# A change to a kernel

A Trainium2 kernel in raw Bass. Each change is traced through the code before it is run; then its result is given, and at the end why.

## The inputs

From the reference program:

~~~python
D_MODEL = 1024
BATCH = 1
SEQ = 1024
DEPTH = 2
CHUNK = 64
HEAD_DIM = 64
ROT_DIM = HEAD_DIM // 4
ROPE_THETA = 500000.0
NORM_EPS = 1e-5
A_HEADS = (D_MODEL // 2) // HEAD_DIM
A_KV_HEADS = max(1, A_HEADS // 4)
WINDOW = 128
WINDOW_CHUNKS = WINDOW // CHUNK
B_HEADS = 4
B_DV = (D_MODEL // 2) // B_HEADS
B_DQK = B_DV // 2
CONV_K = 4
C_HEADS = D_MODEL // HEAD_DIM
C_KV_HEADS = max(1, C_HEADS // 4)
IDX_HEADS = 8
IDX_DIM = 64
TOPK_MAX = 256
QBLOCK = 128
D_FF = 4 * D_MODEL
N_EVEN = (DEPTH + 1) // 2
N_ODD = DEPTH // 2
EVEN_SPLITS = (A_HEADS * HEAD_DIM, A_KV_HEADS * HEAD_DIM, A_KV_HEADS * HEAD_DIM,
               2 * B_HEADS * B_DQK, B_HEADS * B_DV, B_HEADS * B_DV, B_HEADS, B_HEADS)
EVEN_IN = sum(EVEN_SPLITS)
EVEN_OUT = A_HEADS * HEAD_DIM + B_HEADS * B_DV
ODD_SPLITS = (C_HEADS * HEAD_DIM, C_KV_HEADS * HEAD_DIM, C_KV_HEADS * HEAD_DIM,
              IDX_HEADS * IDX_DIM, IDX_DIM, IDX_HEADS)
ODD_IN = sum(ODD_SPLITS)
def setup_inputs(seed: int = 0) -> dict:
    key = jax.random.key(seed)
    ks = jax.random.split(key, 20)
    def nrm(k, shape, scale):
        return jax.random.normal(k, shape, jnp.float32) * scale
    x = nrm(ks[0], (BATCH, SEQ, D_MODEL), 1.0)
    pos0 = jax.random.randint(ks[1], (BATCH, 1), 0, 64, dtype=jnp.int32) * CHUNK
    positions = (pos0 + jnp.arange(SEQ, dtype=jnp.int32)[None, :]).astype(jnp.int32)
    norm_mix = 1.0 + nrm(ks[2], (DEPTH, D_MODEL), 0.05)
    even_w_in = nrm(ks[3], (N_EVEN, D_MODEL, EVEN_IN), D_MODEL ** -0.5)
    even_sinks = nrm(ks[4], (N_EVEN, A_HEADS), 0.5)
    even_conv_w = nrm(ks[5], (N_EVEN, CONV_K, 2 * B_HEADS * B_DQK), CONV_K ** -0.5)
    even_conv_b = nrm(ks[6], (N_EVEN, 2 * B_HEADS * B_DQK), 0.02)
    even_bias_i = nrm(ks[7], (N_EVEN, B_HEADS), 0.1)
    even_bias_f = (jnp.broadcast_to(jnp.linspace(3.0, 6.0, B_HEADS, dtype=jnp.float32), (N_EVEN, B_HEADS))
                   + nrm(ks[8], (N_EVEN, B_HEADS), 0.1))
    even_w_out = nrm(ks[9], (N_EVEN, EVEN_OUT, D_MODEL), EVEN_OUT ** -0.5)
    odd_w_in = nrm(ks[10], (N_ODD, D_MODEL, ODD_IN), D_MODEL ** -0.5)
    odd_idx_k_norm = 1.0 + nrm(ks[11], (N_ODD, IDX_DIM), 0.05)
    odd_w_out = nrm(ks[12], (N_ODD, ODD_OUT, D_MODEL), ODD_OUT ** -0.5)
    norm_mlp = 1.0 + nrm(ks[13], (DEPTH, D_MODEL), 0.05)
    w_up = nrm(ks[14], (DEPTH, D_MODEL, D_FF), D_MODEL ** -0.5)
    w_down = nrm(ks[15], (DEPTH, D_FF, D_MODEL), D_FF ** -0.5)
    final_norm = 1.0 + nrm(ks[16], (D_MODEL,), 0.05)
    return {"x": x, "positions": positions, "norm_mix": norm_mix,
            "even_w_in": even_w_in, "even_sinks": even_sinks, "even_conv_w": even_conv_w,
            "even_conv_b": even_conv_b, "even_bias_i": even_bias_i, "even_bias_f": even_bias_f,
            "even_w_out": even_w_out, "odd_w_in": odd_w_in, "odd_idx_k_norm": odd_idx_k_norm,
            "odd_w_out": odd_w_out, "norm_mlp": norm_mlp, "w_up": w_up, "w_down": w_down,
            "final_norm": final_norm}
def setup_inputs(seed=0):
    import zlib
    import numpy as np
    out = dict(_drawn_inputs(seed))
    spreads = {}
    factors = {'even_sinks': 8.0, 'even_bias_i': 8.0, 'odd_idx_k_norm': 35.907, 'even_conv_b': 3.637}
    for name, (base, spread) in spreads.items():
        noise = np.random.default_rng([zlib.crc32(name.encode()), seed]).standard_normal(out[name].shape)
        drawn = base * np.exp(spread * noise) if base else spread * noise
        out[name] = jnp.asarray(drawn.astype(out[name].dtype))
    for name, factor in factors.items():
        out[name] = (out[name] * factor).astype(out[name].dtype)
    return out
~~~

## The kernel

This version passes the check below. Parts that the changes do not touch are left out, as marked.

~~~python
from contextlib import ExitStack
import numpy as np
import concourse.bass as bass
from concourse import mybir
F32 = mybir.dt.float32
F32R = mybir.dt.float32r
BF16 = mybir.dt.bfloat16
I32 = mybir.dt.int32
I16 = mybir.dt.int16
U16 = mybir.dt.uint16
ALU = mybir.AluOpType
ACT = mybir.ActivationFunctionType
AX = mybir.AxisListType
P = 128
D = 1024
SEQ = 1024
KC = D // P
RT = SEQ // P
# ... lines 19 to 25 left out
B_HEADS, B_DV, B_DK, CONV = 4, 128, 64, 4
# ... lines 27 to 31 left out
NB = 512
# ... lines 33 to 48 left out
        self.nc, self.at, self.end = nc, BASE + start, BASE + end
# ... lines 50 to 76 left out
def norm_transpose(nc, env, tag, g_dram, ahead, load_x=None, src=None):
    X, Thi, Tlo, ident = env["X"], env["Thi"], env["Tlo"], env["ident"]
    with ExitStack() as ctx:
# ... lines 80 to 87 left out
        ps = [ctx.enter_context(nc.psum_tensor(f"{tag}_ps{i}", [P, NB], F32)) for i in range(8)]
        x_in = [sem(f"x_in{r}") for r in range(RT)] if load_x is not None else None
        sums = [sem(f"sums{h}") for h in range(2)]
# ... lines 91 to 94 left out
        block = ctx.enter_context(nc.Block())
# ... lines 96 to 166 left out
def constants(nc, env):
    with ExitStack() as ctx:
        made = new_sem(nc, env, "const_made")
        ident = env["ident"]
        block = ctx.enter_context(nc.Block())
# ... lines 172 to 205 left out
def project(nc, env, tag, w, width, dest, add=False, cols=None, side=None, ahead=None):
# ... lines 207 to 209 left out
    with ExitStack() as ctx:
# ... lines 211 to 216 left out
        ps = [ctx.enter_context(nc.psum_tensor(f"{tag}_ps{i}", [P, NB], F32)) for i in range(RT)]
        hi_done, lo_done, used, summed, out_act, out_dve = map(
            sem, ("hi_done", "lo_done", "used", "summed", "out_act", "out_dve"))
        block = ctx.enter_context(nc.Block())
# ... lines 221 to 318 left out
def mlp(nc, env, tag, weights):
# ... lines 320 to 322 left out
    with ExitStack() as ctx:
# ... lines 324 to 334 left out
        psu = [ctx.enter_context(nc.psum_tensor(f"{tag}_psu{i}", [P, NB], F32)) for i in range(4)]
        psd = [ctx.enter_context(nc.psum_tensor(f"{tag}_psd{i}", [P, NB], F32)) for i in range(4)]
# ... lines 337 to 339 left out
        block = ctx.enter_context(nc.Block())
# ... lines 341 to 455 left out
def final_norm(nc, env, g_dram, out):
    X = env["X"]
    with ExitStack() as ctx:
# ... lines 459 to 465 left out
        sums = [sem(f"sums{h}") for h in range(2)]
        g_in, var, root, rstd, y_done, y_out = map(sem, ("g_in", "var", "root", "rstd", "y_done", "y_out"))
        block = ctx.enter_context(nc.Block())
# ... lines 469 to 500 left out
def rotary_tables(nc, env, positions):
# ... lines 502 to 509 left out
    with ExitStack() as ctx:
# ... lines 511 to 513 left out
        ang, mult, r, arg = (mem.take(f"rot_{n}", [P, RT, NF], F32) for n in ("ang", "mult", "r", "arg"))
        pos_in, made, r_done, arg_done, tables = (new_sem(nc, env, f"rot_{n}") for n in (
            "pos_in", "made", "r_done", "arg_done", "tables"))
        block = ctx.enter_context(nc.Block())
# ... lines 518 to 548 left out
def rotate(nc, eng, env, z, col, heads, tmp, done, base, tiles=range(RT)):
# ... lines 550 to 566 left out
class MlstmPrelude:
    def __init__(self, nc, env, t, mem):
        self.nc, self.Z, self.ident, self.t = nc, env["Z"], env["ident"], t
        H = B_HEADS
# ... lines 571 to 615 left out
        for n, row in enumerate((self.fr, self.ir)):
# ... lines 617 to 678 left out
def window_attention(nc, env, sinks, prelude, mem):
    Z, ident = env["Z"], env["ident"]
    KW = CHUNK + SEQ
    with ExitStack() as ctx:
# ... lines 683 to 694 left out
        ps_s = [ctx.enter_context(nc.psum_tensor(f"wa_ps_s{i}", [P, 4, P], F32)) for i in range(2)]
        ps_t = [ctx.enter_context(nc.psum_tensor(f"wa_ps_t{i}", [P, 4, P], F32)) for i in range(2)]
        ps_q = [ctx.enter_context(nc.psum_tensor(f"wa_ps_q{i}", [P, 4, P], F32)) for i in range(2)]
        ps_o = [ctx.enter_context(nc.psum_tensor(f"wa_ps_o{i}", [P, 8, HD], F32)) for i in range(2)]
        banks = [t[:, :, :].rearrange("p a b -> p (a b)") for t in ps_s + ps_q + ps_t + ps_o]
        (sink_in, rotated, vs_zero, vs_in, k_zero, k_turned, kT_done, q_turned, qT_done, scored, masked, maxed,
         shifted, expd, sunk, summed, inverted, p_turned, pT_done, mixed, written) = map(sem, (
             "sink_in", "rotated", "vs_zero", "vs_in", "k_zero", "k_turned", "kT_done", "q_turned", "qT_done",
             "scored", "masked", "maxed", "shifted", "expd", "sunk", "summed", "inverted", "p_turned", "pT_done",
             "mixed", "written"))
        block = ctx.enter_context(nc.Block())
# ... lines 706 to 717 left out
        def _(dve):
# ... lines 719 to 721 left out
            def finish(i):
# ... lines 723 to 725 left out
                nc.vector.tensor_tensor(Z[:, i, 0:NB].rearrange("p (c a d) -> p c a d", c=4, a=2),
                                        ps_o[i % 2][:, :, :].rearrange("p (c a) d -> p c a d", a=2), rinv,
                                        ALU.mult).then_inc(written, 1)
            for i in range(RT):
                dve.wait_ge(scored, i + 1)
                if i == 0:
                    for a in range(2):
                        nc.vector.memset(ps_s[a][0:CHUNK, :, 0:CHUNK], -1e30).then_inc(masked, 1)
                    dve.wait_ge(masked, 2)
                for a in range(2):
                    nc.vector.tensor_reduce(mx[:, i, a, :], ps_s[a][:, :, :], AX.X, ALU.max).then_inc(maxed, 1)
# ... lines 737 to 742 left out
                for a in range(2):
                    nc.vector.tensor_tensor(prob[:, i % 2, a, :, :], ps_s[a][:, :, :],
# ... lines 745 to 778 left out
                act.wait_ge(shifted, 3 * i + 3)
                nc.scalar.activation(esink[:, i, :, :], esink[:, i, :, :], ACT.Exp).then_inc(sunk, 1)
                if i == 1:
                    prelude.scalar_gates(act)
                if i == 5:
                    prelude.scalar_sigmoids(act)
                if i + 2 < RT:
                    queries(i + 2)
                if i >= 2:
                    act.wait_ge(mixed, i - 1)
                for a in range(2):
                    act.wait_ge(p_turned, 2 * i + a + 1)
                    nc.scalar.activation(probT[:, i % 2, 4 * a:4 * a + 4, :], ps_t[a][:, :, :], ACT.Copy).then_inc(pT_done, 1)
        @block.tensor
        def _(pe):
            prelude.tensor(pe, banks)
            pe.wait_ge(rotated, 6)
            for g in range(A_KV):
                for half in range(2):
                    if g:
                        pe.wait_ge(kT_done, half + 1)
                    for r in range(4):
                        last = turn_twice(nc, ps_t[half][:, r, :], Z[:, 4 * half + r, EK + g * HD:EK + (g + 1) * HD], ident)
                    last.then_inc(k_turned, 1)
            def queries(i):
                if i >= 2:
                    pe.wait_ge(qT_done, i - 1)
                for c in range(4):
                    last = nc.tensor.transpose(ps_q[i % 2][:, c, :], Z[:, i, c * P:(c + 1) * P], ident[:, :])
                last.then_inc(q_turned, 1)
            def scores(i):
                pe.wait_ge(qT_done, i + 1)
                if i:
                    pe.wait_ge(shifted, 3 * i - 1)
                for c in range(4):
                    for a in range(2):
                        g = (2 * c + a) // 4
                        rows = slice(a * CHUNK, (a + 1) * CHUNK)
                        for u in range(2):
                            at = i * P + u * CHUNK
                            last = nc.tensor.matmul(ps_s[a][u * CHUNK:(u + 1) * CHUNK, c, :],
                                                    qT[rows, i % 2, c, u * CHUNK:(u + 1) * CHUNK],
                                                    kT[rows, g, at:at + P], start=True, stop=True)
                last.then_inc(scored, 1)
            def turn(i):
                for a in range(2):
                    pe.wait_ge(expd, 2 * i + a + 1)
                    if i:
                        pe.wait_ge(pT_done, 2 * i - 1 + a)
                    for c in range(4):
                        last = nc.tensor.transpose(ps_t[a][:, c, :], prob[:, i % 2, a, c, :], ident[:, :])
                    last.then_inc(p_turned, 1)
            def mix(i):
                pe.wait_ge(pT_done, 2 * i + 2)
                if i >= 2:
                    pe.wait_ge(written, i - 1)
                for u in range(2):
                    for a in range(2):
                        for c in range(4):
                            h = 2 * c + a
                            g = h // 4
                            v = Z[:, i, EV + g * HD:EV + (g + 1) * HD] if u else vs[:, i, g * HD:(g + 1) * HD]
                            last = nc.tensor.matmul(ps_o[i % 2][u * CHUNK:(u + 1) * CHUNK, h, :],
                                                    probT[:, i % 2, 4 * a + c, u * CHUNK:(u + 1) * CHUNK], v,
                                                    start=True, stop=True)
                last.then_inc(mixed, 1)
            queries(0)
            queries(1)
            pe.wait_ge(kT_done, 4)
            pe.wait_ge(k_zero, 1)
            pe.wait_ge(vs_zero, 1)
            pe.wait_ge(vs_in, 32)
            for i in range(RT):
                scores(i)
                if i + 2 < RT:
                    queries(i + 2)
                if i:
                    mix(i - 1)
                turn(i)
            mix(RT - 1)
# ... lines 859 to 865 stand in the diff
        qk, fr, ir, br = prelude.qk, prelude.fr, prelude.ir, prelude.br
        va = mem.take("ml_va", [P, RT, H, B_DV + 1], F32)
        E = mem.take("ml_E", [P, 2, H, P], F32)
        Wt = mem.take("ml_W", [P, 2, H, P], F32)
        dg = mem.take("ml_dg", [P, H, P], F32)
        late = mem.take("ml_late", [P, P], F32)
        sel = mem.take("ml_sel", [H, H, P], F32)
        last_row = mem.take("ml_last_row", [P, P], F32)
        nat = mem.take("ml_nat", [P, 3, RT, H], F32)
        total = mem.take("ml_total", [P, RT, H], F32)
# ... lines 876 to 883 stand in the diff
         dg_done, e_done, s_done, w_done, mixed, den_abs, den_max, den_inv, written) = map(sem, (
             "consts", "back", "back_done", "tot_mm", "tot_done", "G_done", "emn_sum",
             "emn_done", "va_done", "a_bc", "dg_done", "e_done", "s_done", "w_done", "mixed", "den_abs", "den_max",
             "den_inv", "written"))
        block = ctx.enter_context(nc.Block())
        pairs = [(i, j) for i in range(RT) for j in range(i + 1)]
        @block.gpsimd
        def _(pool):
            nc.gpsimd.memset(sel[:, :, :], 0.0).then_inc(consts, 1)
            nc.gpsimd.memset(last_row[:, :], 0.0).then_inc(consts, 1)
            nc.gpsimd.memset(late[:, :], 0.0).then_inc(consts, 1)
            pool.wait_ge(consts, 3)
            nc.gpsimd.affine_select(out=sel[:, :, :], in_=sel[:, :, :], compare_op=ALU.not_equal, fill=1.0, base=0,
                                    pattern=[[-1, H], [0, P]], channel_multiplier=1).then_inc(consts, 1)
            nc.gpsimd.affine_select(out=last_row[:, :], in_=last_row[:, :], compare_op=ALU.not_equal, fill=1.0,
                                    base=1 - P, pattern=[[0, P]], channel_multiplier=1).then_inc(consts, 1)
            nc.gpsimd.affine_select(out=late[:, :], in_=late[:, :], compare_op=ALU.is_ge, fill=1e30, base=0,
                                    pattern=[[1, P]], channel_multiplier=-1).then_inc(consts, 1)
            nc.gpsimd.memset(va[:, :, :, B_DV:B_DV + 1], 1.0).then_inc(va_done, 1)
            for r in range(RT):
                nc.gpsimd.tensor_copy(va[:, r, :, 0:B_DV],
                                      Z[:, r, EBV:EBV + H * B_DV].rearrange("p (h d) -> p h d", h=H)).then_inc(va_done, 1)
        @block.scalar
        def _(act):
            act.wait_ge(back, 1)
            nc.scalar.activation(nat[:, :, :, :], ps_x[:, 0:3 * RT * H].rearrange("p (a r h) -> p a r h", a=3, r=RT),
                                 ACT.Copy).then_inc(back_done, 1)
            act.wait_ge(emn_sum, 1)
            nc.scalar.activation(emn[:, :, :], emn[:, :, :], ACT.Exp, scale=-1.0).then_inc(emn_done, 1)
            act.wait_ge(G_done, 2 * RT - 1)
            for n, (i, j) in enumerate(pairs):
                if j == 0:
                    act.wait_ge(dg_done, i + 1)
                if n >= 2:
                    act.wait_ge(w_done, n - 1)
                for a in range(2):
                    for c in range(2):
                        h = 2 * c + a
                        src = dg[:, h, :] if j == i else ps_a[:, h, :]
                        nc.scalar.activation(E[:, n % 2, 2 * a + c, :], src, ACT.Exp, scale=-1.0,
                                             bias=G[:, i, j, h:h + 1]).then_inc(e_done, 1)
        @block.vector
        def _(dve):
            dve.wait_ge(back_done, 1)
            nc.vector.tensor_tensor(emn[:, :, :], nat[:, 1, :, :], nat[:, 2, :, :], ALU.add).then_inc(emn_sum, 1)
            dve.wait_ge(tot_mm, 1)
            nc.vector.tensor_copy(total[:, :, :], ps_x[:, P:P + RT * H].rearrange("p (r h) -> p r h", h=H)).then_inc(tot_done, 1)
            dve.wait_ge(tot_done, 1)
            for i in range(RT):
                if i:
                    dve.wait_ge(G_done, 2 * i - 1)
                    nc.vector.tensor_tensor(G[:, i, 0:i, :], G[:, i - 1, 0:i, :],
                                            spread(total[:, i - 1, :].unsqueeze(1), [P, i, H]), ALU.add).then_inc(G_done, 1)
                nc.vector.tensor_copy(G[:, i, i, :], nat[:, 0, i, :]).then_inc(G_done, 1)
            dve.wait_ge(consts, 6)
            def diagonal(i):
                dve.wait_ge(a_bc, i + 1)
                if i:
                    dve.wait_ge(e_done, 4 * pairs.index((i - 1, i - 1)) + 4)
                nc.vector.tensor_tensor(dg[:, :, :], ps_a[:, :, :], spread(late[:, :].unsqueeze(1), [P, H, P]),
# ... lines 944 to 950 stand in the diff
                                               ALU.mult, ALU.max).then_inc(den_abs, 1)
                dve.wait_ge(den_abs, i + 1)
                nc.vector.tensor_tensor(d, num[:, :, :, B_DV], d, ALU.max).then_inc(den_max, 1)
                dve.wait_ge(den_max, i + 1)
                nc.vector.reciprocal(den[:, i, :], den[:, i, :]).then_inc(den_inv, 1)
                dve.wait_ge(den_inv, i + 1)
                for a in range(2):
                    for c in range(2):
                        h = 2 * c + a
                        o = Z[:, i, EBO + h * B_DV:EBO + (h + 1) * B_DV]
                        nc.vector.scalar_tensor_tensor(o, num[:, a, c, 0:B_DV], den[:, i, 2 * a + c:2 * a + c + 1], o,
                                                       ALU.mult, ALU.mult).then_inc(written, 1)
            for n, (i, j) in enumerate(pairs):
                if j == 0:
                    diagonal(i)
                dve.wait_ge(s_done, n + 1)
                dve.wait_ge(e_done, 4 * n + 4)
# ... lines 968 to 975 stand in the diff
        @block.tensor
        def _(pe):
            for n, row in enumerate((ir, br, fr)):
                for r in range(RT):
                    last = nc.tensor.transpose(ps_x[:, (n * RT + r) * H:(n * RT + r + 1) * H], row[:, r * P:(r + 1) * P],
                                               ident[0:H, 0:H])
            last.then_inc(back, 1)
            pe.wait_ge(back_done, 1)
            pe.wait_ge(consts, 6)
            nc.tensor.matmul(ps_x[:, P:P + RT * H], last_row[:, :], nat[:, 1, :, :], start=True, stop=True).then_inc(tot_mm, 1)
            def broadcast(i):
                if i:
                    pe.wait_ge(dg_done, i)
                if i > 1:
                    pe.wait_ge(e_done, 4 * pairs.index((i - 1, i - 1)))
                for h in range(H):
                    last = nc.tensor.matmul(ps_a[:, h, :], sel[:, h, :], fr[:, i * P:(i + 1) * P], start=True, stop=True)
                last.then_inc(a_bc, 1)
            def scores(n):
                i, j = pairs[n]
                if n >= 2:
                    pe.wait_ge(w_done, n - 1)
# ... lines 998 to 1004 stand in the diff
            def mix(n):
# ... lines 1006 to 1017 stand in the diff
            for n, (i, j) in enumerate(pairs):
                if j == 0:
                    broadcast(i)
                scores(n)
                if n:
                    mix(n - 1)
            mix(len(pairs) - 1)
def rotate_all(nc, eng, env, z, col, heads, tmp, done, base):
    v = z[:, :, col:col + heads * HD].rearrange("p r (h d) -> p r h d", d=HD)
    t1, t2 = v[:, :, :, 0:NF], v[:, :, :, NF:ROT]
    c = spread(env["cos"][:, :, :].unsqueeze(2), [P, RT, heads, NF])
    s = spread(env["sin"][:, :, :].unsqueeze(2), [P, RT, heads, NF])
    q = [tmp(j).rearrange("p r (h f) -> p r h f", f=NF) for j in range(4)]
    for j, (a, b) in enumerate(((t1, c), (t2, s), (t2, c), (t1, s))):
        eng.tensor_tensor(q[j], a, b, ALU.mult).then_inc(done, 1)
    eng.wait_ge(done, base + 4)
    eng.tensor_tensor(t1, q[0], q[1], ALU.subtract).then_inc(done, 1)
    eng.tensor_tensor(t2, q[2], q[3], ALU.add).then_inc(done, 1)
INDEX_COLS = ODD_IN - OIQ
ORDER = (0, 7, 2, 3, 1, 6, 5, 4)
GROUPS = ((7, 2, 3), (6, 5, 4))
def key_buffers(nc, env):
    low = Mem(nc, Map.Z + RT * ODD_IN * 4, Map.T)
    high = Mem(nc, Map.W + 24 * KB, Map.SMALL)
    return [{i: (low if i < 5 else high).take(f"{n}{i}", [P, (i + 1) * P], dt) for i in range(EASY, RT)}
            for n, dt in (("hi", I16), ("lo", U16))]
class Selection:
    def __init__(self, nc, env, tag, tiles, hi, lo, mem, junk, pace=0):
        self.nc, self.tiles, self.hi, self.lo, self.junk, self.pace = nc, tiles, hi, lo, junk, pace
        n = len(tiles)
        self.cand, self.count, self.up, self.T, self.TL, self.need = (
            mem.take(f"{tag}_{x}", [P, n], F32) for x in ("cand", "count", "up", "T", "TL", "need"))
        self.step, self.counted, self.masks = (new_sem(nc, env, f"{tag}_{x}") for x in ("step", "counted", "masks"))
        self.work = self.steps()
        self.found = 2 * 16 * (n + 1) + 2 * n
        self.total = self.found + 4 * n
        self.done = 0
    def bisect(self, keys, first, result, n, c):
        nc, m = self.nc, len(self.tiles)
        nc.vector.memset(self.cand[:, :], first).then_inc(self.step, 1)
        n += 1
        bit = 2 ** 15
        while bit:
            self.dve.wait_ge(self.step, n)
            for x, i in enumerate(self.tiles):
                nc.vector.tensor_scalar(self.junk[x][:, 0:(i + 1) * P].bitcast(U16), keys[i][:, :], self.cand[:, x:x + 1],
                                        None, ALU.is_ge, ALU.add, accum_out=self.count[:, x:x + 1]).then_inc(self.counted, 1)
                yield
            c += m
            self.dve.wait_ge(self.counted, c)
            nc.vector.tensor_scalar(self.up[:, :], self.count[:, :], float(TOPK), 0.5, ALU.is_ge,
                                    ALU.subtract).then_inc(self.step, 1)
            n += 1
            self.dve.wait_ge(self.step, n)
            if bit > 1:
                nc.vector.scalar_tensor_tensor(self.cand[:, :], self.up[:, :], float(bit), self.cand[:, :], ALU.mult,
                                               ALU.add).then_inc(self.step, 1)
            else:
                nc.vector.scalar_tensor_tensor(result[:, :], self.up[:, :], -0.5, self.cand[:, :], ALU.add,
                                               ALU.add).then_inc(self.step, 1)
            n += 1
            yield
            bit //= 2
    def steps(self):
        nc, m = self.nc, len(self.tiles)
        yield from self.bisect(self.hi, 0.0, self.T, 0, 0)
        n, c = 33, 16 * m
        self.dve.wait_ge(self.step, n)
        for x, i in enumerate(self.tiles):
            hi, lo, above = self.hi[i][:, :], self.lo[i][:, :], self.junk[x][:, 0:(i + 1) * P].bitcast(U16)
            nc.vector.tensor_scalar(above, hi, self.T[:, x:x + 1], 65535.0, ALU.is_gt, ALU.mult).then_inc(self.step, 1)
            nc.vector.scalar_tensor_tensor(lo, hi, self.T[:, x:x + 1], lo, ALU.is_equal, ALU.mult).then_inc(self.step, 1)
            n += 2
            yield
            self.dve.wait_ge(self.step, n)
            nc.vector.tensor_tensor(lo, lo, above, ALU.max).then_inc(self.step, 1)
            n += 1
            yield
        yield from self.bisect(self.lo, 2.0 ** 15, self.TL, n, c)
        n += 33
# ... lines 1098 to 1139 left out
        last = b == 1 and k == KC - 1
# ... lines 1141 to 1154 left out
        self.g_in, self.squared, self.sums, self.var, self.root, self.rstd, self.normed, self.irot, self.krot = (
            new_sem(nc, env, f"ixp_{n}") for n in ("g_in", "squared", "sums", "var", "root", "rstd", "normed", "irot", "krot"))
# ... lines 1157 to 1191 left out
def indexer(nc, env, hi_keys, lo_keys):
    Z, ident = env["Z"], env["ident"]
    tiles = list(range(RT - 1, EASY - 1, -1))
    place = {i: x for x, i in enumerate(tiles)}
    with ExitStack() as ctx:
# ... lines 1197 to 1207 left out
        ps_x = [ctx.enter_context(nc.psum_tensor(f"ix_ps_x{i}", [P, 4, P], F32)) for i in range(2)]
        ps = [ctx.enter_context(nc.psum_tensor(f"ix_ps{i}", [P, SEQ], F32)) for i in range(3)]
# ... lines 1210 to 1215 left out
        block = ctx.enter_context(nc.Block())
# ... lines 1217 to 1310 left out
def sparse_attention(nc, env, hi_keys, lo_keys, first, small):
    Z, ident = env["Z"], env["ident"]
    H = C_HEADS
    with ExitStack() as ctx:
# ... lines 1315 to 1331 left out
        ps_s = [ctx.enter_context(nc.psum_tensor(f"sa_ps_s{i}", [P, SEQ], F32)) for i in range(2)]
        ps_t = [ctx.enter_context(nc.psum_tensor(f"sa_ps_t{i}", [P, 4, P], F32)) for i in range(2)]
        ps_o = ctx.enter_context(nc.psum_tensor("sa_ps_o", [P, 8, HD], F32))
        ps_x = ctx.enter_context(nc.psum_tensor("sa_ps_x", [P, 4, P], F32))
# ... lines 1336 to 1343 left out
        kbanks = [ps_t[0][:, :, :], ps_t[1][:, :, :], ps_s[0][:, 0:NB].rearrange("p (a b) -> p a b", b=P),
                  ps_s[1][:, 0:NB].rearrange("p (a b) -> p a b", b=P)]
        turns = [(n, b) for n, (i, h) in enumerate(steps) for b in range(i // 4 + 1)]
        turns_at = {nb: m for m, nb in enumerate(turns)}
        block = ctx.enter_context(nc.Block())
# ... lines 1349 to 1357 left out
        def _(pe):
# ... lines 1359 to 1365 left out
            def logits(n):
# ... lines 1367 to 1371 left out
                for part in range(parts(i)):
                    keys = slice(part * NB, min((i + 1) * P, (part + 1) * NB))
                    bank = ps_s[n % 2][:, keys]
# ... lines 1375 to 1485 left out
        def _(dve):
# ... lines 1487 to 1508 left out
            for n in range(len(steps) + 1):
                if n < len(steps):
# ... lines 1511 to 1520 left out
                    nc.vector.tensor_tensor_reduce(prob[:, n % 3, keys], ps_s[n % 2][:, keys], mask(i, keys), -1.0, 3e38,
# ... lines 1522 to 1549 left out
    after = mem.at - BASE
# ... lines 1551 to 1599 left out
~~~

## The check

Each version is built for the chip and then run in the instruction-level simulator with its race detector on. The run must end, and the outputs must be finite and agree with the reference within bounds. A version can fail by a data race, a semaphore race, a deadlock, NaN or inf, wrong values, a read of memory that it has not written, or a refusal by the build. The simulator fills memory that was never written with NaN and refuses most reads of bytes that still belong to an earlier tile.

## Change 1, to the kernel above

~~~diff
--- before.py
+++ after.py
@@ -859,7 +859,6 @@
 def mlstm(nc, env, prelude, mem):
     Z, ident = env["Z"], env["ident"]
     H = B_HEADS
-    NT = RT * (RT + 1) // 2
     with ExitStack() as ctx:
         def sem(n):
             return new_sem(nc, env, f"ml_{n}")
@@ -876,8 +875,8 @@
         G = mem.take("ml_G", [P, RT, RT, H], F32)
         emn = mem.take("ml_emn", [P, RT, H], F32)
         den = mem.take("ml_den", [P, RT, H], F32)
-        ps_s = [ctx.enter_context(nc.psum_tensor(f"ml_ps_s{i}", [P, 2, NB], F32)) for i in range(2)]
-        ps_n = ctx.enter_context(nc.psum_tensor("ml_ps_n", [P, 2, NB], F32))
+        ps_s = [ctx.enter_context(nc.psum_tensor(f"ml_ps_s{i}", [P, NB], F32)) for i in range(2)]
+        ps_n = [ctx.enter_context(nc.psum_tensor(f"ml_ps_n{i}", [P, 2, NB], F32)) for i in range(2)]
         ps_a = ctx.enter_context(nc.psum_tensor("ml_ps_a", [P, H, P], F32))
         ps_x = ctx.enter_context(nc.psum_tensor("ml_ps_x", [P, NB], F32))
         (consts, back, back_done, tot_mm, tot_done, G_done, emn_sum, emn_done, va_done, a_bc,
@@ -944,7 +943,7 @@
                                         ALU.add).then_inc(dg_done, 1)
             def finish(i):
                 dve.wait_ge(mixed, pairs.index((i, i)) + 1)
-                num = ps_n[:, :, 0:2 * (B_DV + 1)].rearrange("p a (c d) -> p a c d", d=B_DV + 1)
+                num = ps_n[i % 2][:, :, 0:2 * (B_DV + 1)].rearrange("p a (c d) -> p a c d", d=B_DV + 1)
                 d = den[:, i, :].rearrange("p (a c) -> p a c", a=2)
                 dve.wait_ge(emn_done, 1)
                 nc.vector.scalar_tensor_tensor(d, num[:, :, :, B_DV], -1.0, emn[:, i, :].rearrange("p (c a) -> p a c", a=2),
@@ -968,8 +967,8 @@
                 if n >= 2:
                     dve.wait_ge(mixed, n - 1)
                 nc.vector.scalar_tensor_tensor(
-                    Wt[:, n % 2, :, :], ps_s[n % 2][:, :, 0:2 * P], B_DK ** -0.5,
-                    E[:, n % 2, :, :].rearrange("p (a c) t -> p a (c t)", a=2), ALU.mult, ALU.mult).then_inc(w_done, 1)
+                    Wt[:, n % 2, :, :].rearrange("p h t -> p (h t)"), ps_s[n % 2][:, :], B_DK ** -0.5,
+                    E[:, n % 2, :, :].rearrange("p h t -> p (h t)"), ALU.mult, ALU.mult).then_inc(w_done, 1)
                 if j == 0 and i:
                     finish(i - 1)
             finish(RT - 1)
@@ -998,7 +997,7 @@
                 for c in range(2):
                     for a in range(2):
                         part = slice(a * B_DK, (a + 1) * B_DK)
-                        last = nc.tensor.matmul(ps_s[n % 2][:, a, c * P:(c + 1) * P],
+                        last = nc.tensor.matmul(ps_s[n % 2][:, (2 * a + c) * P:(2 * a + c + 1) * P],
                                                 qk[part, 2 + c, j * P:(j + 1) * P], qk[part, c, i * P:(i + 1) * P],
                                                 start=True, stop=True)
                 last.then_inc(s_done, 1)
@@ -1006,12 +1005,12 @@
                 i, j = pairs[n]
                 pe.wait_ge(w_done, n + 1)
                 pe.wait_ge(va_done, 2 + j)
-                if j == 0 and i:
-                    pe.wait_ge(written, 4 * i)
+                if j == 0 and i >= 2:
+                    pe.wait_ge(written, 4 * (i - 1))
                 for a in range(2):
                     for c in range(2):
                         h = 2 * c + a
-                        last = nc.tensor.matmul(ps_n[:, a, c * (B_DV + 1):(c + 1) * (B_DV + 1)],
+                        last = nc.tensor.matmul(ps_n[i % 2][:, a, c * (B_DV + 1):(c + 1) * (B_DV + 1)],
                                                 Wt[:, n % 2, 2 * a + c, :], va[:, j, h, :], start=(j == 0 and c == 0),
                                                 stop=(j == i and c == 1), skip_group_check=True)
                 last.then_inc(mixed, 1)
~~~

### Trace

1. The hunks in diff order.
 - Hunk 1 deletes `NT`, a Python local.
 - Hunk 2 shrinks each `ps_s[i]` from `[P, 2, NB]` to `[P, NB]` and makes `ps_n` a list of two `[P, 2, NB]` tensors.
 - Hunk 3 makes `finish(i)` read `ps_n[i % 2]`.
 - Hunk 4 flattens the three operands of the `Wt` product and reads `ps_s[n % 2][:, :]`.
 - Hunk 5 moves the `scores` output from `[:, a, c * P:(c + 1) * P]` to `[:, (2 * a + c) * P:(2 * a + c + 1) * P]`.
 - Hunk 6 relaxes the wait in `mix` from `written >= 4 * i` to `written >= 4 * (i - 1)` for `i >= 2`, and targets `ps_n[i % 2]`.

2. `NT`: is it still used? The body of `mlstm` is printed in full and names `pairs` and `len(pairs)`, never `NT`. Closed.

3. PSUM space. Each fp32 `NB` row is 512 × 4 = 2048 bytes, one bank. Before: `ps_s` 4, `ps_n` 2, `ps_a` 1 (4 × 128 × 4 = 2048), `ps_x` 1, total 8. After: `ps_s` 2, `ps_n` 4, `ps_a` 1, `ps_x` 1, total 8. It fits the eight banks exactly.

4. Do the flattened operands agree in layout? `scores` puts (a, c) at column block 2a + c. The activation writes `E[:, n % 2, 2 * a + c, :]`, and `mix` reads `Wt[:, n % 2, 2 * a + c, :]`. All three flatten to 512 elements in the order (a, c, t). With a=1, c=0, the block is columns 256 to 383 in each. There is one PSUM input and one SBUF tensor input, and the output is SBUF, which is legal on VectorE. The values line up.

5. Is the relaxed `written` wait sufficient? `finish(k)` raises `written` by 4, so it reaches 4(k + 1) after `finish(k)`. `mix` for i=2, j=0 writes `ps_n[0]`, last read by `finish(0)`; it waits for 4(2 - 1) = 4, exactly the end of `finish(0)`. For i=5 it waits for 16, the end of `finish(3)`, which read `ps_n[1]`. For i=7 it waits for 24, the end of `finish(5)`. For i=0 and i=1 the two buffers are fresh and no wait is needed inside this phase.

6. Can that wait deadlock? VectorE runs `finish(i - 1)` after the `Wt` product of pair (i, 0). `finish(i - 2)` was issued at pair (i - 1, 0), well before, and needs `mixed` only up to pair (i - 2, i - 2). PE reaches `mix` of (i, 0) after `scores` of the following pair, whose wait `w_done >= n - 1` concerns an older product. No cycle arises.

7. Does the new overlap touch a shared bank? While `finish(i - 1)` reads `ps_n[(i - 1) % 2]`, PE writes `ps_n[i % 2]`, two other banks. Inside `finish(i - 1)` the wait `mixed >= pairs.index((i - 1, i - 1)) + 1` may now be overshot by later mixes, but a ge-wait stays true, and PE returns to that buffer only after `written` reaches 4i. `den` is indexed by i, and `Z` output columns by i. Ordered.

8. Accumulation in `ps_n`. For each a, `start=(j == 0 and c == 0)` opens the bank and clears its bits; c=1 at j=0 then finds clear bits and overwrites its disjoint columns 129 to 257. Later j add. Each of the two buffers keeps a separate bank for each a, so the scheme is unchanged per buffer. The mix operands span all 128 partitions, so each uses the whole array.

9. Reuse of `ps_s`. `scores(n)` for n=2 waits `w_done >= 1`, the product of n=0, which read the same buffer. `scores(1)` and the product of n=0 are in different banks. In the middle, n=10 waits for 9, which is the product of n=8. The last, n=35, waits for 34, the product of n=33. VectorE against PE on `ps_s` is ordered.

10. PE against PE on `ps_s`: the outputs of one `scores(n)` now share a bank. The loop runs (c, a) = (0,0), (0,1), (1,0), (1,1), with `part = slice(a * B_DK, (a + 1) * B_DK)`. For a=0 both operands lie on partitions 0 to 63; for a=1 on 64 to 127. These contractions of 64 rows occupy different row groups: tile row 0 and tile row 64. For n=0 the outputs are columns 0 to 127, 256 to 383, 128 to 255 and 384 to 511 of the one bank `ps_s[0]`, all 128 partitions each.

11. Does queue order save these four? The Trainium skill's TensorE page says matmuls on distinct row groups run concurrently in the array, starting about 4 ns apart, though they start and end in program order. Its PSUM page says different row tiles cannot access one PSUM bank at the same time and that software must synchronise them; writes from two row tiles of one tiling mode into one bank × quadrant raise `PSUM_COLLISION`, with error 1004 at four or more fp32 columns per matmul. Disjoint columns do not help, since the collision is by bank and quadrant. Each output here is 128 columns over all four quadrants.

12. Is there a wait between them? Only `if n >= 2: pe.wait_ge(w_done, n - 1)` stands before the loops, and `last.then_inc(s_done, 1)` hangs on the fourth matmul. Nothing lies between the a=0 and a=1 matmuls. In the removed layout the index `a` selected the bank, so row tile 0 wrote one bank and row tile 64 the other. Window attention likewise uses `ps_s[a]` with `rows = slice(a * CHUNK, (a + 1) * CHUNK)`. The change drops that separation, and the conflict arises from the first `scores(0)` on.

13. Do other PE writes add to this? `broadcast` uses `sel[:, h, :]` and `fr` on the same four start partitions for all heads, so one row tile writes `ps_a`. The transposes into `ps_x` take rows of four heads. `fr`, `ir` and `br` come from lines left out, so their start partitions are not settled here, but the change leaves them alone.

14. Would values go wrong otherwise? Each score is a group of its own with `start=True, stop=True`, and a clear of another group's bits leaves data intact, so without the overlap the numbers would match the reference.

15. Weighing. The double buffering of `ps_n`, the flattening and the space all hold. The fault is the merged `ps_s` bank: adjacent matmuls of row tiles 0 and 64 write the same bank and quadrants with no semaphore between them, on every one of the 36 pairs. The forecast is a PSUM bank conflict reported at the first `scores`, ahead of any value comparison. The remaining doubt is whether the race detector models row tiles in one bank; if it does not, the version passes.

Verdict before the run: it fails with a data race (chance of passing: 23 in 100).

### Result

The version failed with a data race.

~~~text
PsumBankConflict: PSUM bank conflict (core 0): PE WRITE(ml_ps_s0) and the earlier PE WRITE(ml_ps_s0) both use PSUM bank 0, partitions 0-31, and nothing orders them: the earlier instruction is PE instruction #1486 and engine PE is only synchronized with PE instructions through #1480. PSUM collision: two Tensor Engine matmuls from different row tiles (stationary operands at SBUF partitions 0 and 64, tiling mode 64x128) write the same PSUM bank quadrant (partitions 0-127 and 0-127) without ordering. The PE array runs different row tiles of one tiling mode concurrently; on trn2 this is NRT error 1004 (PSUM_COLLISION) at 4 or more fp32 columns per matmul and silently wrong sums at 1-2 columns.
Prior Instruction I-3239 :  PE Matmult out=[dt.float32@ml_ps_s0_set:[[512, 128], [1, 128]]] in=[dt.float32@ml_qk_1722_set:[[4096, 64], [1, 128]], dt.float32@ml_qk_1722_set+2048:[[4096, 64], [1, 128]]] start_tensor_calc=True stop_tensor_calc=True tile_size=(64, 128) tile_position=(0, 0) 
Current Instruction I-3240 :  PE Matmult out=[dt.float32@ml_ps_s0_set+256:[[512, 128], [1, 128]]] in=[dt.float32@ml_qk_1722_set+262144:[[4096, 64], [1, 128]], dt.float32@ml_qk_1722_set+264192:[[4096, 64], [1, 128]]] start_tensor_calc=True stop_tensor_calc=True tile_size=(64, 128) tile_position=(64, 0) 
~~~

## Trying a fix

Steps 10 to 12 found it. The earlier write to `ml_ps_s0`, row tile 0, is (a, c) = (0, 0); the current one, row tile 64 at +256, is (1, 0). PE is synchronized only through #1480, short of #1486. With eight banks full, a completion wait between the two `a` halves keeps both double buffers.

~~~diff
--- before.py
+++ after.py
@@ -963,5 +963,5 @@
                 if j == 0:
                     diagonal(i)
-                dve.wait_ge(s_done, n + 1)
+                dve.wait_ge(s_done, 2 * n + 2)
                 dve.wait_ge(e_done, 4 * n + 4)
                 if n >= 2:
@@ -995,11 +995,13 @@
                 if n >= 2:
                     pe.wait_ge(w_done, n - 1)
-                for c in range(2):
-                    for a in range(2):
+                for a in range(2):
+                    if a:
+                        pe.wait_ge(s_done, 2 * n + 1)
+                    for c in range(2):
                         part = slice(a * B_DK, (a + 1) * B_DK)
                         last = nc.tensor.matmul(ps_s[n % 2][:, (2 * a + c) * P:(2 * a + c + 1) * P],
                                                 qk[part, 2 + c, j * P:(j + 1) * P], qk[part, c, i * P:(i + 1) * P],
                                                 start=True, stop=True)
-                last.then_inc(s_done, 1)
+                    last.then_inc(s_done, 1)
             def mix(n):
                 i, j = pairs[n]
~~~

Row tile 0 now finishes both column blocks and raises `s_done` to 2n + 1 before row tile 64 starts. VectorE waits for 2n + 2, ending at 72 for 36 pairs. Reuse of the bank remains behind `w_done`. The PE wait needs only an increment already issued, so it adds no cycle, and PSUM stays at eight banks. The remaining risk is a second conflict in code that the first run never reached. Chance of passing: 91 in 100.

The patched version passed the check.

The run confirms that the wait on `s_done` orders the two row tiles and that the version passes with both double buffers and the relaxed `written` wait; the patched version was not run on a chip. It cures the fault. It gives up the overlap of the a=0 and a=1 matmuls within one `scores`, which the bank chosen by `a` had allowed. No other printed place needs mending: window attention still gives each `a` its own bank.

## Why change 1 failed

The rule is on the Trainium skill's PSUM page: TensorE matmuls from different row tiles may not write one PSUM bank and quadrant at the same time, and software must order them. Before the change, the index `a` in `ps_s[n % 2][:, a, c * P:(c + 1) * P]` chose the bank as well as the row tile, so no wait was needed. A chip would fail too: the page reports error 1004 at four or more columns, and each matmul here has 128.

The trace in hindsight. The forecast was right, and steps 10 to 12 decided it. Recounted: 8 banks before and after, 36 pairs, column blocks 0, 256, 128 and 384 in issue order, and `written` thresholds 4, 16 and 24 for i = 2, 5 and 7. Step 13 is loose where it speaks of "four start partitions": an operand has one start partition, and `sel[:, h, :]` spans four rows from it; its conclusion of one row tile is unchanged. Step 13 leaves the start partitions of `fr`, `ir` and `br` open, as they come from left-out lines. The first result settles the doubt in step 15 whether the detector models row tiles in one bank. That run stopped at the first `scores`, before the relaxed `written` wait of steps 5 to 7; the patched version keeps that wait and the two `ps_n` buffers, and passed with them.

To carry over. When a change packs matmul outputs into fewer PSUM banks, check the start partitions of the operands: matmuls on different row tiles must not write one bank and quadrant without an ordering wait between them, even when their output columns are disjoint.
